# A change to a kernel

A Trainium2 kernel in raw Bass. Each change is traced through the code before it is run; then its result is given, and at the end why.

## The inputs

From the reference program:

~~~python
D_MODEL = 1024
BATCH = 1
SEQ = 512
DEPTH = 2
N_EVEN = (DEPTH + 1) // 2
N_ODD = DEPTH // 2
GLA_HEADS = 4
GLA_DK = 64
GLA_DV = 128
GLA_GATE_RANK = 16
GLA_GATE_TAU = 16.0
GLA_CHUNK = 64
DSA_HEADS = 4
DSA_HEAD_DIM = 128
IDX_HEADS = 8
IDX_DIM = 64
DSA_TOPK = 256
POOL_WINDOWS = (2, 4, 8, 16)
POOL_GROUPS = 4
POOL_CH = 128
SB_HEADS = 4
SB_HEAD_DIM = 128
BLOCK_Q = 128
ROPE_THETA = 10000.0
NORM_EPS = 1e-6
D_FF = ((8 * D_MODEL + 3 * 256 - 1) // (3 * 256)) * 256
AB_SPLITS = (GLA_HEADS * GLA_DK, GLA_HEADS * GLA_DK, GLA_HEADS * GLA_DV, GLA_GATE_RANK,
             GLA_HEADS * GLA_DV,
             DSA_HEADS * DSA_HEAD_DIM, DSA_HEADS * DSA_HEAD_DIM, DSA_HEADS * DSA_HEAD_DIM,
             IDX_HEADS * IDX_DIM, IDX_DIM, IDX_HEADS)
AB_IN = sum(AB_SPLITS)
D_MIX_AB = GLA_HEADS * GLA_DV + DSA_HEADS * DSA_HEAD_DIM
CD_SPLITS = (POOL_GROUPS * POOL_CH, SB_HEADS * SB_HEAD_DIM, SB_HEADS * SB_HEAD_DIM,
             SB_HEADS * SB_HEAD_DIM)
def setup_inputs(seed=0):
    out = dict(first_inputs(seed))
    for name, value in second_inputs(seed + 1).items():
        if name != "x":
            out[name + "_2"] = value
    return out
def setup_inputs(seed=0):
    import zlib
    import numpy as np
    out = dict(_drawn_inputs(seed))
    spreads = {}
    factors = {'gla_gate_b': 8.0,
     'gla_out_norm': 2.89,
     'dsa_q_norm': 8.0,
     'dsa_k_norm': 8.0,
     'sb_q_norm': 6.277,
     'sb_k_norm': 6.545,
     'diff_lambda_2': 6.458,
     'diff_subln_w_2': 7.854,
     'norm2_w_2': 3.494,
     'final_norm_w_2': 2.838}
    for name, (base, spread) in spreads.items():
        noise = np.random.default_rng([zlib.crc32(name.encode()), seed]).standard_normal(out[name].shape)
        drawn = base * np.exp(spread * noise) if base else spread * noise
        out[name] = __import__('jax').numpy.asarray(drawn.astype(out[name].dtype))
    for name, factor in factors.items():
        out[name] = (out[name] * factor).astype(out[name].dtype)
    return out
~~~

## The kernel

This version passes the check below. Parts that the changes do not touch are left out, as marked.

~~~python
import numpy as np
from contextlib import ExitStack
# ... lines 3 to 8 stand in the diff
AX = mybir.AxisListType.X
P = 128
D = 1024
KC = D // P
S = 512
NT = S // P
META = 16
SM = S + META
UNIT = 1024
RING = 4
DEPTH = 2
D_FF = 2816
FF = D_FF // P
FFU = 3
D_FF2 = 4096
FF2 = D_FF2 // P
GH, GDK, GDV, GRANK, GCH = 4, 64, 128, 16, 64
NCH = S // GCH
DH = 4
IH, IDIM = 8, 64
TOPK = 128
RH, RDV = 4, 256
# ... lines 31 to 39 left out
def _lay(table, *items):
    at = 0
# ... lines 42 to 47 left out
_E = {}
NC_B = _lay(_E, ("decay", RH * SM), ("dist", SM))
# ... lines 50 to 64 left out
def build(nc, A, plan):
    ctx = ExitStack()
    with ctx:
        def sb(name, shape, dt=F32):
            return ctx.enter_context(nc.sbuf_tensor(name, shape, dt))
        sems = {}
        def sem(name):
            if name not in sems:
                sems[name] = ctx.enter_context(nc.semaphore(name))
# ... lines 74 to 84 stand in the diff
        coef = sb("coef", [P, KC])
        ones = sb("ones", [P, P])
        small = sb("small", [P, 64])
        sq = sb("sq", [P, 2, S])
        rs = sb("rs", [P, 2, S])
        gate = sb("gate", [P, 2, S])
        cond = sb("cond", [P, KC])
# ... lines 92 to 100 stand in the diff
            a = _V[name][0] + i
            return vecs[:, a:a + n]
        def area(start, *items):
            out, at = {}, start
            for name, *dims in items:
                n = int(np.prod(dims))
                v = big[:, at:at + n]
                if len(dims) == 2:
                    v = v.rearrange("p (a b) -> p a b", b=dims[1])
                elif len(dims) == 3:
                    v = v.rearrange("p (a b c) -> p a b c", b=dims[1], c=dims[2])
                out[name] = v
                at += n
            assert at <= BIG, at
            return out, at
# ... lines 116 to 118 left out
        L0, at0 = area(0, ("mix", KC, S), ("cos128", S), ("sin128", S), ("cos64", S), ("sin64", S),
                     ("gk", 2, S), ("gq", 2, S), ("gr", 4, S), ("gv", NT, S), ("qk", 8, S), ("dv", NT, S),
                     ("idx", 5, S), ("iw", 3, IH), ("glow", S))
        G, _ = area(at0, ("gb", 2, S), ("gL", 2, S), ("eb", 2, S), ("QD", 2, S), ("KD", 2, S),
                    ("kd_tm", NT, 2 * P), ("st", 2, NCH, P), ("att", 4, P), ("o", 2, S), ("dec", 2, NCH),
                    ("ada_acc", 2, S), ("ada_w", 2, 2, S))
        ada_first = G["st"].rearrange("p a b c -> p (a b c)").rearrange("p (a b) -> p a b", b=S)
# ... lines 126 to 136 stand in the diff
        R2, _ = area(atd, ("decay", RH, SM), ("dist", SM), ("sT", 2, S))
        F2, atf = area(0, ("L", 2, 2, SM), ("PT", 2, S), ("PTm", 2, P), ("stat", 2, 8))
        OD, _ = area(4 * S + 4 * SM + 8 * S, ("od", 8, S))
        assert atf <= 4 * S + 4 * SM
        CV, _ = area(atr, ("u", 2, SM), ("cv", KC, S))
        uses = {}
        full_count = {}
        by_unit = {}
# ... lines 145 to 152 stand in the diff
        def was_drained(eng, name, i=None):
            b, k = uses[name]
            eng.wait_ge(drained[b], k + 1 if i is None else i + (k + 1))
        def x_chunk(eng, st, k):
            b, use = uses[(st, "y", k % 4)]
            eng.wait_ge(drained[b], use + k // 4 + 1)
# ... lines 159 to 164 stand in the diff
        def _(pe):
            def claim(b, name, unit_ends=False):
                if nuse[b]:
                    pe.wait_ge(drained[b], nuse[b])
                uses[name] = (b, nuse[b])
                nuse[b] += 1
                if not unit_ends:
                    nfull[b] += 1
                    full_count[name] = nfull[b]
# ... lines 174 to 180 stand in the diff
                pe.wait_ge(filled[u % RING], 16 * (u // RING + 1))
                return u % RING
            def stream(name, first, count):
                units.append((name, first, count))
            def fm_tile(name, b, rhs, cols=P, col0=0):
# ... lines 186 to 191 left out
                mm.then_inc(emptied[s], 1)
# ... lines 193 to 222 left out
            def column_sum(name, b, src, sem_in, count, n=S):
                claim(b, name)
                pe.wait_ge(sem_in, count)
                pe.matmul(ps[:, b, 0:n], ones[:, :], src, start=True, stop=True).then_inc(full[b], 1)
# ... lines 227 to 234 left out
            def h_of(st, off=0):
                def f(k):
# ... lines 237 to 258 stand in the diff
                    pe.wait_ge(drained[b], i + base[b])
                return take
# ... lines 261 to 274 left out
            for g in range(ADA_FIRST):
                pe.wait_ge(emptied[ADA_UNITS - 1], g + 1)
                for c in range(NT):
                    mm = pe.matmul(ps[:, 7, g * NT + c:g * NT + c + 1], ada_first[:, g, c * P:(c + 1) * P],
                                   ones[:, 0:1], start=True, stop=True, skip_group_check=True)
            mm.then_inc(full[7], 1)
            def ffn(st, layer):
# ... lines 282 to 299 stand in the diff
                with pe.Fori(0, 2) as i:
                    for q in range(4):
                        take(i, q)
# ... lines 303 to 325 stand in the diff
            claim(0, "glow")
            claim(1, "iw", True)
# ... lines 328 to 336 left out
            mm.then_inc(emptied[s], 1)
# ... lines 338 to 363 left out
                    fm_tile(("qk", t), (2 + t) % 4, h)
# ... lines 365 to 430 left out
            def dsa_rest(n):
# ... lines 432 to 439 left out
                was_drained(pe, ("dsa_pt", n))
# ... lines 441 to 448 left out
                    dsa_rest(n - 1)
                ada_sum("dsa", n)
# ... lines 451 to 457 stand in the diff
            stream("cd", 0, 16)
            for t in range(4):
                fm_tile(("u", t), t, h)
            for t in range(8):
                fm_tile(("sqk", t), t % 4, h)
                if t:
                    column_sum(("sqk_ss", t - 1), 6, sq[:, (t - 1) % 2, :], sem("sqk_squared"), t)
            column_sum(("sqk_ss", 7), 6, sq[:, 1, :], sem("sqk_squared"), 8)
            tm_group("sv", 0)
            for g in range(4):
                claim(7 - g % 2, ("py", g))
                pe.wait_ge(sem("pooled"), g + 1)
# ... lines 470 to 472 left out
            for hd in range(DH):
# ... lines 474 to 491 left out
                for j in range(NT):
                    mm = pe.matmul(ps[:, 6 + hd % 2, j * P:S], L1["sv"][:, j, hd * P:(hd + 1) * P],
                                   B1["w"][:, j, 0:S - j * P], start=j == 0, stop=True,
                                   skip_group_check=True)
                mm.then_inc(full[6 + hd % 2], 1)
# ... lines 497 to 503 stand in the diff
            pe.wait_ge(sem("mn_h"), KC)
            pe.wait_ge(sem("n2_h"), KC)
            h2 = h_of("n2", META)
            stream("in2", 0, 48)
# ... lines 508 to 530 left out
                        pe.wait_ge(sem("tables2_loaded"), 16)
# ... lines 532 to 553 left out
            def branch(st, src, uname, src_done):
                stream(uname, 0, 2 * KC)
                src_done()
                slot = ring_loop(KC // 2, 4)
                take = bank_loop(KC // 2, range(4), [(st, "b", q) for q in range(4)])
# ... lines 559 to 591 left out
            def diff_rest(n):
# ... lines 593 to 596 left out
                src = F2["L"][:, n % 2, 0, :]
# ... lines 598 to 614 left out
            for n in range(len(fsteps) + 1):
                if n < len(fsteps):
                    diff_scores(n)
                if n:
                    diff_rest(n - 1)
                    hd, i = fsteps[n - 1]
                    if i == 0 and hd:
                        column_sum(("fo_ss", hd - 1), 5, sq[:, (hd - 1) % 2, :], sem("fo_squared"), hd)
            column_sum(("fo_ss", FH - 1), 5, sq[:, (FH - 1) % 2, :], sem("fo_squared"), FH)
# ... lines 624 to 627 left out
                wide_tile(("cx", t), 2)
                fm_tile(("cb", t), 4 + t % 2, h2)
# ... lines 630 to 663 stand in the diff
        stream_dram = A["stream"]
        plan.extend(units)
        @block.sync
        def _(sp):
            for s in range(RING):
                sp.dma_start(ring[:, s, :], stream_dram[s, :, :]).then_inc(filled[s], 16)
            with sp.Fori(1, n_units // RING) as i:
                for s in range(RING):
                    sp.wait_ge(emptied[s], i)
                    sp.dma_start(ring[:, s, :], stream_dram[i * RING + s, :, :]).then_inc(filled[s], 16)
            for s in range(n_units % RING):
                sp.wait_ge(emptied[s], n_units // RING)
# ... lines 676 to 681 left out
        def _(act):
            chain = [0]
            def link(ins):
                chain[0] += 1
                ins.then_inc(sem("act_chain"), 1)
                act.wait_ge(sem("act_chain"), chain[0])
            def f(out, in_, func, **kw):
                return act.activation(out, in_, func, **kw)
            def drain(ins, b):
                return ins.then_inc(drained[b], 1)
# ... lines 692 to 696 left out
            act.dma_start(L0["mix"][:, 0, :].bitcast(I32), A["positions"].partition_broadcast(P)).then_inc(sem("pos_loaded"), 16)
# ... lines 698 to 708 left out
            def norm(st, src, ready_k, n=S):
                for k in range(KC):
                    ready_k(k)
                    if k >= 2:
                        act.wait_ge(sem(st + "_summed"), k - 1)
                    f(sq[:, k % 2, 0:n], src[:, k, :], ACT.Square).then_inc(sem(st + "_squared"), 1)
                rstd(rs[:, 0, 0:n], (st, "ss"), D, sem(st + "_rs"))
# ... lines 716 to 779 left out
                    f(sq[:, t % 2, :], L0["qk"][:, t, :], ACT.Square).then_inc(sem("qk_squared"), 1)
# ... lines 781 to 795 left out
                    act.wait_ge(sem("gla_out_done"), head - 1)
# ... lines 797 to 806 left out
                        act.wait_ge(sem("gla_out_done"), GH)
# ... lines 808 to 823 left out
            def dsa_out(n):
                i, hd = n // DH, n % DH
                b = ready(act, ("dsa_o", n))
                drain(f(L0["mix"][:, 4 + hd, i * P:(i + 1) * P], ps[:, b, 0:P], ACT.Copy), b)
            NS = NT * DH
# ... lines 829 to 834 left out
                if n >= 2:
                    dsa_out(n - 2)
            norm("f0", xres, lambda k: x_chunk(act, "m0", k))
            ffn("f0")
            act.wait_ge(sem("n1_free"), 1)
            act.dma_start(big[:, atd:atd + NC_B], A["tables2"]).then_inc(sem("tables2_loaded"), 16)
            act.dma_start(poolw[:, :, :], A["pool_w"]).then_inc(sem("pool_w_loaded"), 16)
            tables()
            norm("n1", xres, lambda k: x_chunk(act, "f0", k))
            for t in range(4):
                b = ready(act, ("u", t))
                drain(f(L1["u"][:, t, META:SM], ps[:, b, :], ACT.Copy), b)
            def sqk_rstd(t):
                if t >= 2:
                    act.wait_ge(sem("sqk_normed"), t - 1)
                rstd(rs[:, t % 2, :], ("sqk_ss", t), P, sem("sqk_rs"))
            for t in range(8):
                b = ready(act, ("sqk", t))
                drain_link(f(L1["qk"][:, t, :], ps[:, b, :], ACT.Copy), ("sqk", t))
# ... lines 854 to 857 left out
                f(sq[:, t % 2, :], L1["qk"][:, t, :], ACT.Square).then_inc(sem("sqk_squared"), 1)
# ... lines 859 to 864 left out
            for hd in range(DH):
# ... lines 866 to 873 left out
                if hd:
                    b = ready(act, ("so", hd - 1))
                    drain(f(L1["mix"][:, 4 + hd - 1, :], ps[:, b, :], ACT.Copy), b)
                for n, j in enumerate(reversed(range(NT))):
                    w = S - j * P
                    was_drained(act, ("aft", hd, j))
                    f(B1["w"][:, j, 0:w], B1["lb"][:, j, 0:w], ACT.Exp).then_inc(sem("sb_e"), 1)
            b = ready(act, ("so", DH - 1))
            drain(f(L1["mix"][:, 7, :], ps[:, b, :], ACT.Copy), b)
            norm("f1", xres, lambda k: x_chunk(act, "m1", k))
            ffn("f1")
            act.wait_ge(sem("meta_loaded"), 16)
            x_chunk(act, "f1", KC - 1)
            tables()
            norm("mn", metaT, lambda k: None, META)
            act.wait_ge(sem("mn_h"), KC)
            norm("n2", xres, lambda k: x_chunk(act, "f1", k))
            for t in range(4):
                b = ready(act, ("rq", t))
                drain(f(RET["rq"][:, t, :], ps[:, b, :], ACT.Copy), b)
            def wide(dst, name, scale=1.0):
                for n in range(2):
                    b = ready(act, (name, n))
                    drain(f(dst[:, n * SM // 2:(n + 1) * SM // 2], ps[:, b, 0:SM // 2], ACT.Copy, scale=scale), b)
# ... lines 898 to 975 left out
            for t in range(KC):
                if t >= 2:
                    was_drained(act, ("cb", t - 2))
                wide(CV["u"][:, t % 2, :], ("cc", t))
# ... lines 980 to 992 stand in the diff
            weights = G["ada_w"]
            def load(slot, unit):
                pool.dma_start(weights[:, slot, :, :], A["ada_rest"][unit, :, :, :]).then_inc(sem(f"ada_filled{slot}"), 16)
            def group(i, h, refill=ADA_UNITS, first=False):
                acc = G["ada_acc"][:, h, :]
                for j in range(ADA_UNITS):
                    slot = j % SLOTS
                    w = weights[:, slot, :, :]
                    pool.wait_ge(sem(f"ada_filled{slot}"), i * 64 + 16 * (2 * h + j // 2 + 1))
                    pool.tensor_tensor(w, w, cond[:, 2 * j:2 * j + 2].unsqueeze(2).broadcast_to((P, 2, S)), ALU.mult)                        .then_inc(sem("ada_scaled"), 1)
# ... lines 1003 to 1007 left out
                    else:
                        for kk in range(2):
                            pool.wait_ge(sem("ada_added"), i * (2 * ADA_ADDS) + (ADA_ADDS * h + 2 * j - 1 + kk))
                            pool.tensor_tensor(acc, acc, w[:, kk, :], ALU.add).then_inc(sem("ada_added"), 1)
# ... lines 1012 to 1014 left out
            pool.wait_ge(emptied[ADA_UNITS - 1], ADA_FIRST)
# ... lines 1016 to 1019 left out
            with pool.Fori(1, ADA_REST // 2 - 1) as i:
                for h in range(2):
# ... lines 1022 to 1027 stand in the diff
            def link(ins):
                chain[0] += 1
                ins.then_inc(sem("dve_chain"), 1)
                dve.wait_ge(sem("dve_chain"), chain[0])
            def drain(ins, b):
                return ins.then_inc(drained[b], 1)
            def drain_link(ins, name):
                drain(ins, uses[name][0])
                was_drained(dve, name)
            tt, stt, ts = dve.tensor_tensor, dve.scalar_tensor_tensor, dve.tensor_scalar
# ... lines 1038 to 1047 left out
            with dve.Fori(0, ADA_FIRST) as i:
                acc = ada_first[:, bass.ds(i, 1), :]
                for j in range(ADA_UNITS):
                    for kk in range(2):
# ... lines 1052 to 1059 left out
                        else:
                            if kk == 0:
                                dve.wait_ge(emptied[j - 1], i + 1)
                            ins = stt(acc, w, ck, acc, ALU.mult, ALU.add)
                        ins.then_inc(emptied[j] if kk else sem("ada_half"), 1)
            b = ready(dve, "ada_first")
            drain_link(tt(mod[:, 0:ADA_FIRST * NT], ps[:, b, 0:ADA_FIRST * NT], V("ada_b", 0, ADA_FIRST * NT), ALU.add),
                       "ada_first")
# ... lines 1068 to 1073 stand in the diff
                    weight = coef[:, :]
                dve.wait_ge(sem(st + "_rs"), 1)
                for k in range(KC):
                    out = dst(k)
                    ins = stt(out, src[:, k, :], weight[:, k:k + 1], rs[:, 0, 0:n], ALU.mult, ALU.mult)
                    if layer is not None:
                        link(ins)
                        ins = ts(out, out, M(layer, part, k), None, ALU.add)
                    ins.then_inc(sem(st + "_h"), 1)
            def hd_(off=0, n=S):
                return lambda k: hbuf[:, k, off:off + n]
            def add_out(st, layer=None, part=0):
                with dve.Fori(0, 2) as i:
                    for q in range(4):
                        b = ready(dve, (st, "y", q), i)
                        xk = xres[:, bass.ds(i * 4 + q, 1), :]
                        y = ps[:, b:b + 1, :]
                        if layer is None:
                            drain(tt(xk, y, xk, ALU.add), b)
                        else:
                            g = mod[:, bass.ds(i * 4 + (layer * 48 + part * KC + q), 1)]
                            drain(stt(xk, y, g, xk, ALU.mult, ALU.add), b)
            def ffn(st):
                with dve.Fori(0, FF // 2) as i:
# ... lines 1098 to 1104 stand in the diff
            pos, ang, turns = L0["mix"][:, 1, :], L0["mix"][:, 2, :], L0["mix"][:, 3, :]
            link(dve.tensor_copy(pos, L0["mix"][:, 0, :].bitcast(I32)))
# ... lines 1107 to 1173 left out
                        ins = dve.tensor_copy(G["st"][:, p, 1, :], kv)
# ... lines 1175 to 1192 left out
                tt(L0["mix"][:, head, :], o, L0["gr"][:, head, :], ALU.mult).then_inc(sem("gla_out_done"), 1)
# ... lines 1194 to 1219 left out
            def dsa_front(n):
# ... lines 1221 to 1225 left out
                drain_link(stt(T["P"][:, n % 2, 0:w], ps[:, b, 0:w], HEAD_SCALE, T["keep"][:, i, 0:w],
# ... lines 1227 to 1229 left out
            def dsa_back(n):
                w = (n // DH + 1) * P
                dve.wait_ge(sem("dsa_exp"), n + 1)
# ... lines 1233 to 1238 stand in the diff
                    dsa_front(n)
                if n:
                    dsa_back(n - 1)
# ... lines 1242 to 1249 stand in the diff
            dve.memset(L1["u"][:, :, 0:META], 0.0)
            link(dve.memset(L1["s"][:, :, 0:META], 0.0))
            dve.memset(L1["pooled"][:, :, 0:1], 0.0).then_inc(sem("n1_free"), 1)
            norm("n1", xres, V("mix_norm", KC, KC), hd_(), 1, 0)
# ... lines 1254 to 1260 left out
                drain(dve.tensor_copy(L1["sv"][:, i, :], ps[:, b, :]), b)
            for g, win in enumerate(WINDOWS):
                was_drained(dve, ("u", g))
                u = L1["u"][:, g, :]
                src, width, w = u, 1, 0
                while width < win:
                    dst = L1["s"][:, w, :]
                    link(tt(dst[:, META:SM], src[:, META:SM], src[:, META - width:SM - width], ALU.add))
                    src, width, w = dst, 2 * width, 1 - w
# ... lines 1270 to 1274 left out
                tt(out[:, 0:16], out[:, 0:16], u[:, META:META + 16], ALU.subtract).then_inc(sem("pooled"), 1)
            for hd in range(DH):
                for n, j in enumerate(reversed(range(NT))):
# ... lines 1278 to 1281 left out
                    drain(stt(B1["lb"][:, j, 0:w], ps[:, b, 0:w], 0.0, B1["L"][:, j, 0:w], ALU.min, ALU.subtract), b)
                    tt(B1["nl"][:, j, 0:P], B1["nl"][:, j, 0:P], C("strict"), ALU.mult).then_inc(sem("sb_nl"), 1)
                for n, j in enumerate(reversed(range(NT))):
# ... lines 1285 to 1295 stand in the diff
            norm("mn", metaT, V("norm1", 0, KC), hd_(0, META), n=META)
            norm("n2", xres, V("norm1", 0, KC), hd_(META))
# ... lines 1298 to 1306 left out
            dve.wait_ge(sem("tables2_loaded"), 16)
# ... lines 1308 to 1346 left out
            def diff_front(n):
# ... lines 1348 to 1353 left out
                L = F2["L"][:, n % 2, :, :]
# ... lines 1355 to 1387 left out
            for t in range(KC):
                u = CV["u"][:, t % 2, :]
                cv = CV["cv"][:, t, :]
                was_drained(dve, (("cc", t), 1))
                for n in range(2):
                    b = ready(dve, (("cx", t), n))
                    uh = u[:, n * SM // 2:(n + 1) * SM // 2]
                    drain_link(tt(uh, uh, ps[:, b, 0:SM // 2], ALU.mult), (("cx", t), n))
                link(ts(cv, u[:, META - 2:SM - 2], V("conv", t), None, ALU.mult))
                link(stt(cv, u[:, META - 1:SM - 1], V("conv", KC + t), cv, ALU.mult, ALU.add))
                link(stt(cv, u[:, META:SM], V("conv", 2 * KC + t), cv, ALU.mult, ALU.add))
# ... lines 1399 to 1408 stand in the diff
    return w.reshape(KC, P, -1, P).transpose(2, 1, 0, 3).reshape(-1, P, UNIT)
def _tm(w, n0, n1):
    w = w[:, n0:n1]
    return w.reshape(4, 2, P, -1, S).transpose(3, 0, 2, 1, 4).reshape(-1, P, UNIT)
def _deep(w):
    f = w.shape[0] // P
    n = -(-f // 8)
    t = np.zeros((KC, P, n * 8, P), w.dtype)
    t[:, :, :f] = w.reshape(f, P, KC, P).transpose(2, 1, 0, 3)
    return t.reshape(KC, P, n, UNIT).transpose(0, 2, 1, 3).reshape(-1, P, UNIT)
# ... lines 1419 to 1440 left out
def kernel(**a):
# ... lines 1442 to 1458 left out
    packs = {
# ... lines 1460 to 1465 left out
        "cd": lambda: np.concatenate([_fm(cd, 0, 1536), _tm(cd, 1536, 2048)]),
        "cd_out": lambda: _fm(a["cd_w_out"][0], 0, D),
        "in2": lambda: np.concatenate([_fm(w2, 0, 1024), _fm(w2, 2048, 3072), _tm(w2, 1024, 2048),
# ... lines 1469 to 1475 stand in the diff
    vecs = np.concatenate([
        _cols(a["mix_norm"]), _cols(a["ffn_norm"]), _cols(a["ada_b"]), _cols(a["c"]), _cols(a["gla_gate_b"]),
# ... lines 1478 to 1480 left out
    consts, tables2 = _consts()
# ... lines 1482 to 1494 left out
    A = {k: nc.dram_tensor(f"in_{k}", v.shape, mybir.dt.from_np(v.dtype), kind="ExternalInput").ap()
         for k, v in arrays.items()}
    A["stream"] = nc.dram_tensor("in_stream", (n_units, P, UNIT), F32, kind="ExternalInput").ap()
    A["out"] = nc.dram_tensor("out_0", (P, KC, S), F32, kind="ExternalOutput").ap()
# ... lines 1499 to 1506 left out
~~~

## The check

Each version is built for the chip and then run in the instruction-level simulator with its race detector on. The run must end, and the outputs must be finite and agree with the reference within bounds. A version can fail by a data race, a semaphore race, a deadlock, NaN or inf, wrong values, a read of memory that it has not written, or a refusal by the build. The simulator fills memory that was never written with NaN and refuses most reads of bytes that still belong to an earlier tile. The race detector takes semaphore waits and drains, with what follows from them, as order. Queue order serves between TensorE's matmuls and transposes, except in the row-tile case below; on another engine it does not order a compute instruction's write after an earlier compute instruction's read, whatever the distance. It also counts as data races, when nothing orders them, two engines on one PSUM bank and 32-partition quadrant, reads included; two matmuls from different row tiles of one tiling mode into one bank and quadrant; and two Pool instructions in which different Q7 cores both read or both write the same 16 partitions, the cores being counted from each operand's start partition. A wait on an engine's compute instruction covers its earlier compute instructions. Most reads of SBUF or PSUM bytes last written under another tensor's name are refused, padding included.

## Change 1, to the kernel above

~~~diff
--- before.py
+++ after.py
@@ -3,6 +3,7 @@
 import concourse.bass as bass
 from concourse import mybir
 F32 = mybir.dt.float32
+F32R = mybir.dt.float32r
 I32 = mybir.dt.int32
 ALU = mybir.AluOpType
 ACT = mybir.ActivationFunctionType
@@ -74,11 +75,17 @@
             return sems[name]
         filled = [sem(f"filled{s}") for s in range(RING)]
         emptied = [sem(f"emptied{s}") for s in range(RING)]
+        upper_made = [sem(f"upper_made{s}") for s in range(RING)]
+        halves_read = [sem(f"halves_read{s}") for s in range(RING)]
         full = [sem(f"full{b}") for b in range(8)]
         drained = [sem(f"drained{b}") for b in range(8)]
         ring = sb("ring", [P, RING, UNIT])
         xres = sb("xres", [P, KC, S])
+        hbuf_at = nc.sbuf_base
         hbuf = sb("hbuf", [P, KC, SM])
+        BIG = 34816
+        big_at = nc.sbuf_base
+        big = sb("big", [P, BIG])
         consts = sb("consts", [P, NC_A])
         vecs = sb("vecs", [P, NV])
         mod = sb("mod", [P, 2 * 48])
@@ -92,9 +99,16 @@
         gate_up = sb("gate_up", [GRANK, GH * GDK])
         metaT = sb("metaT", [P, KC, META])
         lamp = sb("lamp", [FHD, 2])
-        BIG = 34800
-        big = sb("big", [P, BIG])
         ps = ctx.enter_context(nc.psum_tensor("ps", [P, 8, S], F32))
+        def f32r(name, at, *dims):
+            return nc.alloc_sbuf_tensor_at(name, [P, *dims], F32R, offset=at).ap()
+        x_hi = f32r("x_hi", hbuf_at, KC, S)
+        x_lo = f32r("x_lo", big_at, KC, S)
+        halves = f32r("halves", big_at + 4 * KC * S, RING, 2, UNIT)
+        hid_at = big_at + 4 * (KC * S + RING * 2 * UNIT)
+        hid = f32r("hid", hid_at, 2, FF, S)
+        HALF2 = FF2 // 2
+        hid2 = f32r("hid2", hid_at, 2, HALF2, S)
         def C(name):
             return consts[:, _C[name][0]:_C[name][1]]
         def V(name, i=0, n=1):
@@ -126,11 +140,13 @@
         QD, KD = G["QD"], G["KD"]
         T, _ = area(at0, ("keep", NT, S), ("rel", 2, S), ("P", 2, S), ("PT", 2, S), ("stat", 2, 4),
                     ("score", S), ("top", 8))
-        L1, at1 = area(0, ("mix", KC, S), ("qk", 8, S), ("sv", NT, S), ("u", 4, SM), ("s", 2, SM),
-                       ("pooled", 2, S), ("poolw", 4, P))
+        L1, at1 = area(0, ("mix", KC, S), ("u", 4, SM), ("s", 2, SM), ("pooled", 2, S), ("poolw", 4, P))
+        at_att = KC * S + RING * 2 * UNIT
+        assert at1 <= at_att
+        L1b, at1 = area(at_att, ("qk", 8, S), ("sv", NT, S))
+        L1.update(L1b)
         poolw = L1["poolw"]
         B1, _ = area(at1, ("L", 4, S), ("nl", 4, S), ("lb", 4, S), ("w", 4, S))
-        HID, _ = area(0, ("hid", FF2, S))
         RET, atr = area(0, ("rq", 4, S), ("rk", 4, SM), ("rg", 8, S), ("rv", NT, D), ("rvm", D),
                         ("merged", KC, S))
         DF, atd = area(atr, ("dq", 8, S), ("dk", 8, SM), ("dv", NT, D), ("dvm", D))
@@ -145,8 +161,8 @@
         def ready(eng, name, i=None):
             b, k = uses[name]
             if name in by_unit:
-                s, n, step = by_unit[name]
-                eng.wait_ge(emptied[s], n if i is None else i * step + n)
+                read, n, step = by_unit[name]
+                eng.wait_ge(read, n if i is None else i * step + n)
             else:
                 eng.wait_ge(full[b], full_count[name])
             return b
@@ -159,6 +175,7 @@
         block = ctx.enter_context(nc.Block())
         units = []
         state = {"u": 0}
+        split_at = {}
         nuse = [0] * 8
         nfull = [0] * 8
         @block.tensor
@@ -174,7 +191,7 @@
             def with_unit(*names):
                 u = state["u"] - 1
                 for name in names:
-                    by_unit[name] = (u % RING, u // RING + 1, 0)
+                    by_unit[name] = (emptied[u % RING], u // RING + 1, 0)
             def unit():
                 u = state["u"]
                 state["u"] += 1
@@ -237,22 +254,37 @@
                     return hbuf[:, k, off:off + S]
                 return f
             loop = {}
-            def ring_loop(n_iter, per_iter):
+            def ring_loop(n_iter, per_iter, split=None):
                 assert per_iter % RING == 0
                 base = state["u"]
                 state["u"] += n_iter * per_iter
-                loop.update(base=base, step=per_iter // RING)
+                before = sum(n for _, n, _ in split_at.values()) // RING
+                if split:
+                    split_at[split] = (base, n_iter * per_iter, before)
+                loop.update(base=base, step=per_iter // RING, split=split, before=before)
                 def slot(i, n):
                     u = base + n
-                    pe.wait_ge(filled[u % RING], i * (16 * per_iter // RING) + 16 * (u // RING + 1))
+                    if split:
+                        pe.wait_ge(emptied[u % RING], i * (per_iter // RING) + (u // RING + 1))
+                    else:
+                        pe.wait_ge(filled[u % RING], i * (16 * per_iter // RING) + 16 * (u // RING + 1))
                     return u % RING
                 return slot
+            def products(out, s, k, hi, lo, start, stop):
+                upper, lower = halves[:, s, 0, k * P:(k + 1) * P], halves[:, s, 1, k * P:(k + 1) * P]
+                pe.matmul(out, upper, hi, start=start, stop=False)
+                pe.matmul(out, upper, lo, start=False, stop=False)
+                return pe.matmul(out, lower, hi, start=False, stop=stop)
             def bank_loop(n_iter, banks, names, per_result=1):
                 base = {}
                 for n, (b, name) in enumerate(zip(banks, names)):
                     uses[name] = (b, nuse[b])
                     u = loop["base"] + (n + 1) * per_result - 1
-                    by_unit[name] = (u % RING, u // RING + 1, loop["step"])
+                    if loop["split"]:
+                        count = loop["before"] + ((n + 1) * per_result - 1) // RING + 1
+                        by_unit[name] = (halves_read[u % RING], count, loop["step"])
+                    else:
+                        by_unit[name] = (emptied[u % RING], u // RING + 1, loop["step"])
                     base[b] = nuse[b]
                     nuse[b] += n_iter
                 def take(i, b):
@@ -282,18 +314,17 @@
                 norm_sum(st)
                 pe.wait_ge(sem(st + "_h"), KC)
                 stream(f"w1_{layer}", 0, 2 * FF)
-                slot = ring_loop(FF // 2, 4)
+                slot = ring_loop(FF // 2, 4, (st, "up"))
                 take = bank_loop(FF // 2, range(4), [(st, "up", q) for q in range(4)])
                 with pe.Fori(0, FF // 2) as i:
                     for q in range(4):
                         take(i, q)
                         s = slot(i, q)
                         for k in range(KC):
-                            mm = pe.matmul(ps[:, q, :], ring[:, s, k * P:(k + 1) * P], hbuf[:, k, 0:S],
-                                           start=k == 0, stop=k == KC - 1)
-                        mm.then_inc(emptied[s], 1)
+                            mm = products(ps[:, q, :], s, k, x_hi[:, k, :], x_lo[:, k, :], k == 0, k == KC - 1)
+                        mm.then_inc(halves_read[s], 1)
                 stream(f"w2_{layer}", 0, KC * FFU)
-                slot = ring_loop(2, 4 * FFU)
+                slot = ring_loop(2, 4 * FFU, (st, "down"))
                 for b in (1, 3):
                     pe.wait_ge(drained[b], nuse[b])
                 take = bank_loop(2, range(4), [(st, "y", q) for q in range(4)], FFU)
@@ -303,23 +334,23 @@
                         for f in range(FF):
                             if f % 8 == 0:
                                 s = slot(i, FFU * q + f // 8)
-                            mm = pe.matmul(ps[:, q, :], ring[:, s, (f % 8) * P:(f % 8 + 1) * P],
-                                           HID["hid"][:, f, :], start=f == 0, stop=f == FF - 1)
+                            mm = products(ps[:, q, :], s, f % 8, hid[:, 0, f, :], hid[:, 1, f, :],
+                                          f == 0, f == FF - 1)
                             if f % 8 == 7:
-                                mm.then_inc(emptied[s], 1)
-                        mm.then_inc(emptied[s], 1)
-            def mix_out(st, name, mixv):
+                                mm.then_inc(halves_read[s], 1)
+                        mm.then_inc(halves_read[s], 1)
+            def mix_out(st, name):
+                pe.wait_ge(sem(st + "_split"), KC)
                 stream(name, 0, KC)
-                slot = ring_loop(2, 4)
+                slot = ring_loop(2, 4, (st, "out"))
                 take = bank_loop(2, range(4), [(st, "y", q) for q in range(4)])
                 with pe.Fori(0, 2) as i:
                     for q in range(4):
                         take(i, q)
                         s = slot(i, q)
                         for k in range(KC):
-                            mm = pe.matmul(ps[:, q, :], ring[:, s, k * P:(k + 1) * P], mixv[:, k, :],
-                                           start=k == 0, stop=k == KC - 1)
-                        mm.then_inc(emptied[s], 1)
+                            mm = products(ps[:, q, :], s, k, x_hi[:, k, :], x_lo[:, k, :], k == 0, k == KC - 1)
+                        mm.then_inc(halves_read[s], 1)
             pe.wait_ge(sem("n0_h"), KC)
             stream("ab", 0, 30)
             h = h_of("n0")
@@ -451,7 +482,7 @@
             pe.wait_ge(sem("gla_out_done"), GH)
             for n in (-2, -1):
                 was_drained(pe, ("dsa_o", len(steps) + n))
-            mix_out("m0", "ab_out", L0["mix"])
+            mix_out("m0", "ab_out")
             ffn("f0", 0)
             norm_sum("n1")
             pe.wait_ge(sem("n1_h"), KC)
@@ -497,7 +528,7 @@
             was_drained(pe, ("py", 3))
             for hd in range(DH):
                 was_drained(pe, ("so", hd))
-            mix_out("m1", "cd_out", L1["mix"])
+            mix_out("m1", "cd_out")
             ffn("f1", 1)
             norm_sum("mn", META)
             norm_sum("n2")
@@ -630,34 +661,36 @@
             branch("br2", CV["cv"], "br2", lambda: was_drained(pe, ("cb", KC - 1)))
             for b in (1, 3):
                 pe.wait_ge(drained[b], nuse[b])
-            mix_out("m2", "w_out2", RET["merged"])
+            mix_out("m2", "w_out2")
             norm_sum("f2")
             pe.wait_ge(sem("f2_h"), KC)
-            stream("up2", 0, FF2)
-            slot = ring_loop(FF2 // 4, 4)
-            take = bank_loop(FF2 // 4, range(4), [("f2", "up", q) for q in range(4)])
-            with pe.Fori(0, FF2 // 4) as i:
-                for q in range(4):
-                    take(i, q)
-                    s = slot(i, q)
-                    for k in range(KC):
-                        mm = pe.matmul(ps[:, q, :], ring[:, s, k * P:(k + 1) * P], hbuf[:, k, 0:S],
-                                       start=k == 0, stop=k == KC - 1)
-                    mm.then_inc(emptied[s], 1)
-            stream("down2", 0, KC * 4)
-            slot = ring_loop(2, 16)
-            pe.wait_ge(sem("f2_hid"), FF2)
-            take = bank_loop(2, range(4), [("f2", "y", q) for q in range(4)], 4)
-            with pe.Fori(0, 2) as i:
-                for q in range(4):
-                    take(i, q)
-                    for f in range(FF2):
-                        if f % 8 == 0:
-                            s = slot(i, 4 * q + f // 8)
-                        mm = pe.matmul(ps[:, q, :], ring[:, s, (f % 8) * P:(f % 8 + 1) * P],
-                                       HID["hid"][:, f, :], start=f == 0, stop=f == FF2 - 1)
-                        if f % 8 == 7:
-                            mm.then_inc(emptied[s], 1)
+            for half in range(2):
+                st = f"f2{half}"
+                stream("up2", half * HALF2, HALF2)
+                slot = ring_loop(HALF2 // 4, 4, (st, "up"))
+                take = bank_loop(HALF2 // 4, range(4), [(st, "up", q) for q in range(4)])
+                with pe.Fori(0, HALF2 // 4) as i:
+                    for q in range(4):
+                        take(i, q)
+                        s = slot(i, q)
+                        for k in range(KC):
+                            mm = products(ps[:, q, :], s, k, x_hi[:, k, :], x_lo[:, k, :], k == 0, k == KC - 1)
+                        mm.then_inc(halves_read[s], 1)
+                stream("down2", half * KC * 2, KC * 2)
+                slot = ring_loop(2, 8, (st, "down"))
+                for b in range(4):
+                    pe.wait_ge(drained[b], nuse[b])
+                take = bank_loop(2, range(4), [(st, "y", q) for q in range(4)], 2)
+                with pe.Fori(0, 2) as i:
+                    for q in range(4):
+                        take(i, q)
+                        for f in range(HALF2):
+                            if f % 8 == 0:
+                                s = slot(i, 2 * q + f // 8)
+                            mm = products(ps[:, q, :], s, f % 8, hid2[:, 0, f, :], hid2[:, 1, f, :],
+                                          f == 0, f == HALF2 - 1)
+                            if f % 8 == 7:
+                                mm.then_inc(halves_read[s], 1)
             norm_sum("nf")
         n_units = sum(c for _, _, c in units)
         assert n_units == state["u"] == N_UNITS, (n_units, state["u"])
@@ -980,13 +1013,17 @@
             branch("br2")
             tables()
             norm("f2", xres, lambda k: x_chunk(act, "m2", k))
-            with act.Fori(0, FF2 // 4) as i:
-                for q in range(4):
-                    b = ready(act, ("f2", "up", q), i)
-                    drain(f(gate[:, q % 2, :], ps[:, b, :], ACT.Relu), b)
-                    was_drained(act, ("f2", "up", q), i)
-                    f(HID["hid"][:, bass.ds(i * 4 + q, 1), :], gate[:, q % 2, :], ACT.Square).then_inc(sem("f2_hid"), 1)
-            norm("nf", xres, lambda k: x_chunk(act, "f2", k))
+            for half in range(2):
+                st = f"f2{half}"
+                with act.Fori(0, HALF2 // 4) as i:
+                    for q in range(4):
+                        b2, use = uses[(st, "up", (q + 2) % 4)]
+                        act.wait_ge(drained[b2], i + (use + (1 if q >= 2 else 0)))
+                        b = ready(act, (st, "up", q), i)
+                        f(gate[:, q % 2, :], ps[:, b, :], ACT.Relu).then_inc(sem("f2_relu"), 1)
+                        act.wait_ge(sem("f2_relu"), i * 4 + (half * HALF2 + q + 1))
+                        f(sq[:, q % 2, :], gate[:, q % 2, :], ACT.Square).then_inc(sem("f2_squares"), 1)
+            norm("nf", xres, lambda k: x_chunk(act, "f21", k))
         @block.gpsimd
         def _(pool):
             SLOTS = 2
@@ -1022,6 +1059,33 @@
                     group(i, h)
             group(ADA_REST // 2 - 1, 0)
             group(ADA_REST // 2 - 1, 1, refill=ADA_UNITS - SLOTS)
+            def split_units(*section):
+                base, count, before = split_at[section]
+                with pool.Fori(0, count // RING) as i:
+                    for n in range(RING):
+                        u = base + n
+                        s = u % RING
+                        w = ring[:, s, :]
+                        pool.wait_ge(filled[s], i * 16 + 16 * (u // RING + 1))
+                        pool.wait_ge(halves_read[s], i + before)
+                        pool.tensor_tensor(halves[:, s, 0, :], w, ones[:, 0:1].broadcast_to((P, UNIT)), ALU.mult)\
+                            .then_inc(upper_made[s], 1)
+                        pool.wait_ge(upper_made[s], i + (before + 1))
+                        pool.tensor_tensor(halves[:, s, 1, :], w, halves[:, s, 0, :].bitcast(F32), ALU.subtract)\
+                            .then_inc(emptied[s], 1)
+            pool.wait_ge(sem("gla_out_done"), GH)
+            split_units("m0", "out")
+            split_units("f0", "up")
+            split_units("f0", "down")
+            was_drained(pool, ("py", 3))
+            split_units("m1", "out")
+            split_units("f1", "up")
+            split_units("f1", "down")
+            pool.wait_ge(drained[3], uses[("br2", "b", 3)][1] + KC // 2)
+            split_units("m2", "out")
+            for half in range(2):
+                split_units(f"f2{half}", "up")
+                split_units(f"f2{half}", "down")
         @block.vector
         def _(dve):
             chain = [0]
@@ -1068,6 +1132,32 @@
             def M(layer, part, k=0, n=1):
                 a = layer * 48 + part * KC + k
                 return mod[:, a:a + n]
+            def split(v, st, k):
+                link(dve.tensor_copy(x_hi[:, k, :], v))
+                tt(x_lo[:, k, :], v, x_hi[:, k, :].bitcast(F32), ALU.subtract).then_inc(sem(st + "_split"), 1)
+            def split_norm(st, src, weight, layer=None, part=0):
+                if layer is not None:
+                    link(stt(coef[:, :], M(layer, part + 1, 0, KC), 1.0, weight, ALU.add, ALU.mult))
+                    weight = coef[:, :]
+                dve.wait_ge(sem(st + "_rs"), 1)
+                def scaled(k):
+                    stt(gate[:, k % 2, :], src[:, k, :], weight[:, k:k + 1], rs[:, 0, :], ALU.mult, ALU.mult)\
+                        .then_inc(sem(st + "_scaled"), 1)
+                def upper(k):
+                    shift = 0.0 if layer is None else M(layer, part, k)
+                    dve.wait_ge(sem(st + "_scaled"), k + 1)
+                    ts(x_hi[:, k, :], gate[:, k % 2, :], shift, None, ALU.add).then_inc(sem(st + "_upper"), 1)
+                def lower(k):
+                    shift = 0.0 if layer is None else M(layer, part, k)
+                    dve.wait_ge(sem(st + "_upper"), k + 1)
+                    stt(x_lo[:, k, :], gate[:, k % 2, :], shift, x_hi[:, k, :].bitcast(F32), ALU.add, ALU.subtract)\
+                        .then_inc(sem(st + "_h"), 1)
+                for k in range(KC):
+                    if k >= 2:
+                        dve.wait_ge(sem(st + "_h"), k - 1)
+                    scaled(k)
+                    upper(k)
+                    lower(k)
             def norm(st, src, weight, dst, layer=None, part=0, n=S, src_ready=None):
                 if layer is not None:
                     link(stt(coef[:, :], M(layer, part + 1, 0, KC), 1.0, weight, ALU.add, ALU.mult))
@@ -1098,7 +1188,13 @@
                     for p in range(2):
                         was_drained(dve, (st, "up", 2 * p), i)
                         b = ready(dve, (st, "up", 2 * p + 1), i)
-                        drain(tt(HID["hid"][:, bass.ds(i * 2 + p, 1), :], gate[:, p:p + 1, :], ps[:, b:b + 1, :], ALU.mult), b)
+                        g = gate[:, p:p + 1, :]
+                        hi, lo = (hid[:, half, bass.ds(i * 2 + p, 1), :] for half in range(2))
+                        tt(g, g, ps[:, b:b + 1, :], ALU.mult).then_inc(sem(st + "_hidden"), 1)
+                        dve.wait_ge(sem(st + "_hidden"), i * 2 + p + 1)
+                        dve.tensor_copy(hi, g).then_inc(sem(st + "_upper_half"), 1)
+                        dve.wait_ge(sem(st + "_upper_half"), i * 2 + p + 1)
+                        drain(tt(lo, g, hi.bitcast(F32), ALU.subtract), b)
             norm("n0", xres, V("mix_norm", 0, KC), hd_(), 0, 0)
             dve.wait_ge(sem("pos_loaded"), 16)
             dve.wait_ge(sem("consts_loaded"), 16)
@@ -1233,6 +1329,8 @@
                 link(dve.reciprocal(T["stat"][:, n % 2, 2:3], T["stat"][:, n % 2, 1:2]))
                 ts(T["P"][:, n % 2, 0:w], T["P"][:, n % 2, 0:w], T["stat"][:, n % 2, 2:3], None, ALU.mult)\
                     .then_inc(sem("dsa_probs"), 1)
+            for k in range(GH):
+                split(L0["mix"][:, k, :], "m0", k)
             NS = NT * DH
             for n in range(NS + 1):
                 if n < NS:
@@ -1242,8 +1340,11 @@
             was_drained(dve, ("ada", ADA_REST - 1))
             rest = mod[:, ADA_FIRST * NT:2 * 48]
             link(tt(rest, rest, V("ada_b", ADA_FIRST * NT, ADA_REST * NT), ALU.add))
+            for hd in range(DH):
+                was_drained(dve, ("dsa_o", NS - DH + hd))
+                split(L0["mix"][:, GH + hd, :], "m0", GH + hd)
             add_out("m0", 0, 2)
-            norm("f0", xres, V("ffn_norm", 0, KC), hd_(), 0, 3)
+            split_norm("f0", xres, V("ffn_norm", 0, KC), 0, 3)
             ffn("f0")
             add_out("f0", 0, 5)
             x_chunk(dve, "f0", KC - 1)
@@ -1285,11 +1386,20 @@
                     w = S - j * P
                     b = ready(dve, ("aft", hd, j))
                     drain(tt(B1["lb"][:, j, 0:w], B1["lb"][:, j, 0:w], ps[:, b, 0:w], ALU.subtract), b)
+                if hd == 0:
+                    for k in range(4):
+                        was_drained(dve, ("py", k))
+                        split(L1["mix"][:, k, :], "m1", k)
+                else:
+                    was_drained(dve, ("so", hd - 1))
+                    split(L1["mix"][:, 3 + hd, :], "m1", 3 + hd)
                 for n, j in enumerate(reversed(range(NT))):
                     dve.wait_ge(sem("sb_e"), NT * hd + n + 1)
                     tt(B1["w"][:, j, 0:P], B1["w"][:, j, 0:P], C("strict"), ALU.mult).then_inc(sem("sb_w"), 1)
+            was_drained(dve, ("so", DH - 1))
+            split(L1["mix"][:, KC - 1, :], "m1", KC - 1)
             add_out("m1", 1, 2)
-            norm("f1", xres, V("ffn_norm", KC, KC), hd_(), 1, 3)
+            split_norm("f1", xres, V("ffn_norm", KC, KC), 1, 3)
             ffn("f1")
             add_out("f1", 1, 5)
             x_chunk(dve, "f1", KC - 1)
@@ -1399,10 +1509,22 @@
                 b = ready(dve, ("cb", t))
                 drain(tt(cv, cv, ps[:, b, :], ALU.mult), b)
             branch("br2", False)
+            for k in range(KC):
+                split(RET["merged"][:, k, :], "m2", k)
             add_out("m2")
-            norm("f2", xres, V("norm2", 0, KC), hd_())
-            add_out("f2")
-            x_chunk(dve, "f2", KC - 1)
+            split_norm("f2", xres, V("norm2", 0, KC))
+            for half in range(2):
+                st = f"f2{half}"
+                with dve.Fori(0, HALF2 // 4) as i:
+                    for q in range(4):
+                        hi, lo = (hid2[:, part, bass.ds(i * 4 + q, 1), :] for part in range(2))
+                        v = sq[:, q % 2:q % 2 + 1, :]
+                        dve.wait_ge(sem("f2_squares"), i * 4 + (half * HALF2 + q + 1))
+                        dve.tensor_copy(hi, v).then_inc(sem("f2_upper_half"), 1)
+                        dve.wait_ge(sem("f2_upper_half"), i * 4 + (half * HALF2 + q + 1))
+                        drain(tt(lo, v, hi.bitcast(F32), ALU.subtract), uses[(st, "up", q)][0])
+                add_out(st)
+            x_chunk(dve, "f21", KC - 1)
             norm("nf", xres, V("final", 0, KC), hd_())
 def _fm(w, n0, n1):
     w = w[:, n0:n1]
@@ -1469,7 +1591,7 @@
                                        _fm(w2, 3072, 5120), _tm(w2, 5120, 6144), conv]),
         "br0": lambda: br(0), "br1": lambda: br(1), "br2": lambda: br(2),
         "w_out2": lambda: _fm(a["w_out_2"][0], 0, D), "up2": lambda: _fm(a["w_up_2"][0], 0, D_FF2),
-        "down2": lambda: _deep(a["w_down_2"][0]),
+        "down2": lambda: np.concatenate([_deep(a["w_down_2"][0][:D_FF2 // 2]), _deep(a["w_down_2"][0][D_FF2 // 2:])]),
     }
     lam = np.zeros((P, 4), a["diff_lambda_2"].dtype)
     lam[:FHD] = a["diff_lambda_2"][0].T
~~~

### Trace

1. The hunks, in order:
   - New `F32R`; semaphores `upper_made[s]` and `halves_read[s]`; `big` moved up and grown to 34816 floats.
   - `x_hi` over `hbuf`; `x_lo`, `halves`, `hid`, `hid2` over `big`.
   - `L1` reordered, with `qk`/`sv` moved to `at_att`; `HID` removed.
   - `by_unit` carries a semaphore; `ring_loop`/`bank_loop` gain a split mode; `products` issues three matmuls.
   - PE `ffn`, `mix_out` and f2 run on halves; f2 goes in two passes.
   - ACT f2 writes `sq`; Pool gains `split_units`.
   - DVE gains `split`, `split_norm`, a three-part `ffn` and an f2 loop; `down2` is repacked.

2. Addresses in floats from `big_at`.
   - `x_lo`: 8·512 = 4096, so 0..4096. `halves`: 4·2·1024 = 8192, so 4096..12288.
   - `hid`: 2·22·512 = 22528, so 12288..34816, exactly BIG. `hid2`: 2·16·512 = 16384, ending at 28672.
   - The pool grows by 16 floats, or 64 bytes a partition, so space is no issue.

3. Do the ring counts hold? Sections are 8, 44, 24, 8, 44, 24, 8, 16, 16, 16, 16 units, all multiples of RING. `before` is therefore exact per slot whatever the base modulo 4.
   - m0: `before`=0. Pool trip 0 waits `halves_read` ≥ 0 and trip 1 waits ≥ 1.
   - f0 up: `before`=2, trips 0..10, the last waiting for 12. f0 down starts at 13, which is 2+11.
   - In down, FFU=3 gives `halves_read` increments at f=7, 15, 21. Result offsets 2, 5, 8, 11 give counts before+1, +2, +3, +3 with step 3. They agree with the increments.

4. Is `emptied` raced when its writer changes from PE to Pool and back? The next writer waits on `filled[s]`, whose DMA waited on the earlier `emptied[s]`. Each unit has one increment, so the chain is ordered.

5. Pool's first halves overlay L0 `cos128` through `gv` (4096..12288). `pool.wait_ge(sem("gla_out_done"), GH)` follows the GLA outputs and their PE reads of `gv`. The last readers of the rotary tables for `idx` stand in left-out lines, so no finding can rest there.

6. `split` for m0: `x_lo[:, k]` covers the same bytes as `mix` chunk k. `link(dve.tensor_copy(x_hi...))` precedes the in-place subtraction, and DVE reads `v` under the `big` name before renaming the bytes. Chunks 4..7 wait for `was_drained(dve, ("dsa_o", NS - DH + hd))`. PE holds for `m0_split` ≥ 8.

7. `split_norm`: `gate` slot k%2 is rewritten at k≥2 only after `_h` ≥ k-1. `upper` waits `_scaled` k+1 and `lower` waits `_upper` k+1. PE waits `_h` = 8. The missing link before the final increments is covered by those semaphores.

8. DVE `ffn`: the product waits on `_hidden` i·2+p+1, 1 at first and 22 at the end. The copy waits on `_upper_half` likewise. The bank's drain rides on the last subtraction, which also ends the `gate` read. PE waits on banks 1 and 3 before down, so all `hid` is written.

9. New layout of L1: `mix` 0..4096, `u` to 6208, `s` to 7264, `pooled` to 8288, `poolw` to 8800, within 12288. `qk` runs to 16384, `sv` to 18432, B1 to 26624. Pool's m1 halves overlay `u`, `s`, `pooled` and `poolw`, and `was_drained(pool, ("py", 3))` follows their last PE reads.

10. What else lives high in `big` while `hid` is used? RET is 2048+2112+4096+4096+1024+4096 = 17472 = `atr`. DF is 4096+4224+4096+1024 = 13440, so `atd` = 30912. NC_B = 4·528+528 = 2640, so tables2 occupy 30912..33552.

11. The table is written by `act.dma_start(big[:, atd:atd + NC_B], A["tables2"])`, issued after `n1_free` and before `norm("n1"...)`. R2's `decay` and `dist` view it, and they are used only in the second model, behind `dve.wait_ge(sem("tables2_loaded"), 16)`. Between the two lies `ffn("f1")`.
   - Relative to `hid`, the table starts at 18624. Half 1 starts at 11264, so it begins at (18624−11264)/512 = 14.4 and ends near 19.5. Thus `hid[:, 1, 14..19, :]` lies over it, in DVE trips i = 7..9.
   - The removed `HID` ended at 16384 and never reached it. B1 ends at 26624, so n1 and m1 leave the table intact.

12. Is the DMA at least ordered before those DVE writes? The printed waits on `tables2_loaded` are PE's and DVE's, both in the second model, after f1. DVE reaches trip 7 of f1 through `_hidden`, `ready` and `drained`, none of which the DMA increments. The issue of ACT's later instructions by itself shows only that the DMA was issued. The `poolw` load has its own semaphore, and the Trainium skill's DMA page says completion is not FIFO per issuing engine. The DMA write and the `lo` write are two writes to the same bytes, likely unordered.

13. Should the DMA land early, as is likely in time, the later read of `decay` finds bytes last written as `hid` rather than `big`. That read would be refused on every schedule, at a later point than step 12.

14. Remaining places.
   - m2: Pool's halves cover RET bytes 4096..12288 and wait for `drained[3]` of br2's last result. `merged` (13376..17472) is split by DVE before `hid2` is written over it.
   - f2: ACT waits `drained` of bank (q+2)%4, so `sq` and `gate` slot q%2 are free. PE waits on all four banks before down, which replaces the removed `f2_hid` wait.
   - `down2` is repacked as two `_deep` of 2048 rows, 16 units each, matching `half * KC * 2`.

15. The forecast is failure. Every schedule has `hid` of f1 covering tables2. The first event is the DVE write in f1 against a load that no wait orders before it: a data race. The refused read of the overwritten table would follow if the race went unreported, and is the main alternative.

Verdict before the run: it fails with a data race (chance of passing: 4 in 100).

### Result

The version read memory that it had not written, or went out of bounds.

~~~text
RuntimeError: Attempt to read data for sbuf tensor big (id: 9) accessed memory that's potentially conflicting with
  - hid_52 (line 104, 
~~~

## Trying a fix

Steps 11 and 13 found this: the refused read of `big` names `hid_52`, which fits `tables2` at 30912..33552 under f1's `hid`; the message is cut before its addresses. The load must follow f1's last `hid` read, and the existing `x_chunk` wait supplies that without moving any area.

~~~diff
--- before.py
+++ after.py
@@ -871,5 +871,4 @@
             ffn("f0")
             act.wait_ge(sem("n1_free"), 1)
-            act.dma_start(big[:, atd:atd + NC_B], A["tables2"]).then_inc(sem("tables2_loaded"), 16)
             act.dma_start(poolw[:, :, :], A["pool_w"]).then_inc(sem("pool_w_loaded"), 16)
             tables()
@@ -918,4 +917,5 @@
             act.wait_ge(sem("meta_loaded"), 16)
             x_chunk(act, "f1", KC - 1)
+            act.dma_start(big[:, atd:atd + NC_B], A["tables2"]).then_inc(sem("tables2_loaded"), 16)
             tables()
             norm("mn", metaT, lambda k: None, META)
~~~

The last f1 drain follows DVE's `hid` writes and PE's final down products, so the moved load is ordered after both and gives the bytes back to `big`. Its count stays 16, and PE and DVE already wait for it before use. No space changes. The remaining risk is a second fault in the new overlays, such as Pool's first halves over L0 or a left-out reader of padding, which this refusal may have hidden. Chance of passing: 77 in 100.

The patched version passed the check.

The run confirms that issuing the `tables2` load after f1 removes the refusal, and that no second fault in the overlays hid behind it in the check; the patched version was not run on a chip. The patch cures the fault: the table is now written after the `hid` bytes are dead. It gives up the load's overlap with n1, m1 and f1, and keeps the whole split into halves. The printed lines show no other place to mend.

## Why change 1 failed

The rule that decides comes from the check: most reads of SBUF bytes last written under another tensor's name are refused. `hid` is a tensor of its own, while `decay` and `dist` are views of `big`. Before the change `HID` was a view of `big` that ended at 16384, below `atd`, so an early load survived f1.

With the early load landed first, a chip would use low halves of f1's hidden values as decay factors; that harm follows from the code's addresses and was not run.

The trace in hindsight. Step 11 found the cause and step 13 the refusal that came, but step 15 put another event first: "The first event is the DVE write in f1 against a load that no wait orders before it: a data race." No run reported that race.

Step 12's reasoning about the order, and with it step 15's, does not hold: both loads go out on ACT's queue and use the same 16 SDMA engines, and by the DMA page an engine's increment lands only after its earlier writes, so PE's wait on the full 16 of the `poolw` load covers the `tables2` write, and DVE learns of it through the `py` waits before f1. That the run ended with the refusal and not with a race report fits this order.

The refusal needed only the order load, overwrite, read, which the waits secure here, so it deserved first place. Step 13's "on every schedule" holds, and its opening, "Should the DMA land early", is always met, since the load lands before the overwrite. Step 8 names two waits one instruction too early: in the code the copy waits on `_hidden` and the subtraction on `_upper_half`, with the counts it gives, and the verdict does not turn on it. The patched version does not have the overwrite, since the load follows f1.

To carry over. When a new tensor is laid over an arena, compare its full extent with every preload that must outlive its writes, and check whether the load is issued before or after them. A table already loaded and then overwritten under another name, with the load ordered before the overwrite, points first to the refused read.
